# A change to a kernel

A Trainium2 kernel in Tile. Each change is traced through the code before it is run; then its result is given, and at the end why.

## The inputs

From the reference program:

~~~python
D_MODEL = 1024
BATCH = 1
SEQ = 2048
DEPTH = 1
DEC_BATCH = 1
DEC_SEQ = 256
PAST_LEN = 128
D_PLE = 256
CHUNK = 64
N_DIR = 2
EPS = 1e-6
GLA_HEADS = 4
GLA_KEY = D_MODEL // 2
GLA_VAL = D_MODEL
GLA_DK = GLA_KEY // GLA_HEADS
GLA_DV = GLA_VAL // GLA_HEADS
GLA_RANK = 16
GLA_TAU = 16.0
SSD_WIDTH = D_MODEL
SSD_HEADDIM = 64
SSD_HEADS = SSD_WIDTH // SSD_HEADDIM
SSD_GROUPS = 4
SSD_HPG = SSD_HEADS // SSD_GROUPS
SSD_STATE = 128
SSD_CONV = 5
SSD_XBC = SSD_WIDTH + 2 * SSD_GROUPS * SSD_STATE
MIX_WIDTH = GLA_VAL + SSD_WIDTH
SPLIT_SIZES = (GLA_KEY, GLA_KEY, GLA_VAL, GLA_VAL, N_DIR * GLA_RANK,
               SSD_WIDTH, SSD_XBC, N_DIR * SSD_HEADS)
IN_WIDTH = (2 * GLA_KEY + 2 * GLA_VAL + N_DIR * GLA_RANK
            + SSD_WIDTH + SSD_XBC + N_DIR * SSD_HEADS)
kernel_name = "hybrid_gla_ssd_parallel_encoder"
_drawn_inputs = setup_inputs
def setup_inputs(seed: int = 0) -> dict:
    key = jax.random.key(seed)
    ks = jax.random.split(key, 24)
    nrm = jax.random.normal
    f32 = jnp.float32
    dt0 = jnp.exp(jax.random.uniform(ks[12], (DEPTH, N_DIR, SSD_HEADS), f32,
                                     float(np.log(1e-3)), float(np.log(1e-1))))
    return {
        "x_prompt": nrm(ks[0], (BATCH, SEQ, D_MODEL), f32),
        "x_sample": nrm(ks[1], (DEC_BATCH, DEC_SEQ, D_MODEL), f32),
        "p_prompt": nrm(ks[2], (DEPTH, BATCH, SEQ, D_PLE), f32),
        "p_sample": nrm(ks[3], (DEPTH, DEC_BATCH, DEC_SEQ, D_PLE), f32),
        "norm_g": 1.0 + 0.02 * nrm(ks[4], (DEPTH, D_MODEL), f32),
        "w_in": nrm(ks[5], (DEPTH, D_MODEL, IN_WIDTH), f32) * D_MODEL ** -0.5,
        "w_gla_gate": nrm(ks[6], (DEPTH, N_DIR, GLA_RANK, GLA_KEY), f32) * GLA_RANK ** -0.5,
        "b_gla_gate": 0.1 * nrm(ks[7], (DEPTH, N_DIR, GLA_KEY), f32),
        "gla_onorm_g": 1.0 + 0.02 * nrm(ks[8], (DEPTH, GLA_DV), f32),
        "conv_w": nrm(ks[9], (DEPTH, SSD_CONV, SSD_XBC), f32) * SSD_CONV ** -0.5,
        "conv_b": 0.02 * nrm(ks[10], (DEPTH, SSD_XBC), f32),
        "dt_bias": dt0 + jnp.log(-jnp.expm1(-dt0)),
        "a_log": jnp.log(jax.random.uniform(ks[11], (DEPTH, N_DIR, SSD_HEADS), f32, 1.0, 16.0)),
        "d_skip": 1.0 + 0.1 * nrm(ks[13], (DEPTH, SSD_HEADS), f32),
        "ssd_norm_g": 1.0 + 0.02 * nrm(ks[14], (DEPTH, SSD_WIDTH), f32),
        "w_out": nrm(ks[15], (DEPTH, MIX_WIDTH, D_MODEL), f32) * MIX_WIDTH ** -0.5,
        "w_ple_gate": nrm(ks[16], (DEPTH, D_MODEL, D_MODEL), f32) * D_MODEL ** -0.5,
        "w_ple_proj": nrm(ks[17], (DEPTH, D_PLE, D_MODEL), f32) * D_PLE ** -0.5,
        "ple_norm_g": 1.0 + 0.02 * nrm(ks[18], (DEPTH, D_MODEL), f32),
        "final_norm_g": 1.0 + 0.02 * nrm(ks[19], (D_MODEL,), f32),
    }
def setup_inputs(seed=0):
    import zlib
    import numpy as np
    out = dict(_drawn_inputs(seed))
    spreads = {}
    factors = {'norm_g': 2.942,
     'b_gla_gate': 4.23,
     'gla_onorm_g': 23.759,
     'conv_b': 20.976,
     'ssd_norm_g': 42.888,
     'ple_norm_g': 200.0,
     'final_norm_g': 22.763,
     'd_skip': 63.655}
    for name, (base, spread) in spreads.items():
        noise = np.random.default_rng([zlib.crc32(name.encode()), seed]).standard_normal(out[name].shape)
        drawn = base * np.exp(spread * noise) if base else spread * noise
        out[name] = __import__('jax').numpy.asarray(drawn.astype(out[name].dtype))
    for name, factor in factors.items():
        out[name] = (out[name] * factor).astype(out[name].dtype)
    return out
~~~

## The kernel

This version passes the check below. Parts that the changes do not touch are left out, as marked.

~~~python
import math
from contextlib import ExitStack
import concourse.bass as bass
import concourse.tile as tile
from concourse import mybir
from concourse._compat import with_exitstack
F32 = mybir.dt.float32
F32R = mybir.dt.float32r
AF = mybir.ActivationFunctionType
ALU = mybir.AluOpType
PSUM = bass.MemoryType.PSUM
DRAM = bass.MemoryType.DRAM
P = 128
T = 256
C = 128
NBP, NBS = 8, 1
NB = NBP + NBS
NT = NB * T
KT = 8
NH = 4
EPS = 1e-6
TAU = 16.0
QS = 128 ** -0.5
CLAMP = -40.0 * TAU
@with_exitstack
def hybrid(ctx, tc, xT, pT, wsec, wsmall, wlast, wproj, wgate, bgate, norm_g, gla_g,
           conv_w, conv_b, dt_bias, a_log, d_skip, ssd_g, ple_g, fin_g, levels, out):
    nc = tc.nc
    ve, sc, po, te, sy = nc.vector, nc.scalar, nc.gpsimd, nc.tensor, nc.sync
    const = ctx.enter_context(tc.tile_pool(name="const", bufs=1))
    dram = ctx.enter_context(tc.tile_pool(name="scratch", bufs=1, space=DRAM))
    wpool = ctx.enter_context(tc.tile_pool(name="wpool", bufs=1))
    upool = ctx.enter_context(tc.tile_pool(name="upool", bufs=1))
    pp = ctx.enter_context(tc.tile_pool(name="pp", bufs=1, space=PSUM))
    def bank(tag, shape, name):
        return pp.tile(shape, F32, name=name, tag=tag, bufs=3 if tag == "pj" else 5)
    uD = [dram.tile([P, KT, T], F32, name=f"uD{b}") for b in range(NB)]
    lrD = [dram.tile([96, T], F32, name=f"lrD{b}") for b in range(NB)]
    laD = [dram.tile([NH, P, 2, T], F32, name=f"laD{b}") for b in range(NB)]
    fbD = [dram.tile([32, T], F32, name=f"fbD{b}") for b in range(NB)]
    ebD = [dram.tile([32, T], F32, name=f"ebD{b}") for b in range(NB)]
    mixD = [dram.tile([8, P, 2, T], F32, name=f"mixD{b}") for b in range(NB)]
    ssD = [dram.tile([8, 1, T], F32, name=f"ssD{b}") for b in range(NB)]
    zD = [dram.tile([P, 2, T], F32, name=f"zD{b}") for b in range(NB)]
    UD = [[dram.tile([P, 2, T], F32, name=f"UD{b}_{q}") for q in range(2)] for b in range(NB)]
    SbD = [dram.tile([2, P, T], F32, name=f"SbD{b}") for b in range(NB)]
    hD = [dram.tile([P, KT, T], F32, name=f"hD{b}") for b in range(NB)]
    h1D = [dram.tile([P, KT, T], F32, name=f"h1D{b}") for b in range(NB)]
    ident = const.tile([P, P], F32, name="ident")
    po.memset(ident, 0.0)
    po.affine_select(out=ident, in_=ident, compare_op=ALU.not_equal, fill=1.0, base=0,
                     pattern=[[-1, P]], channel_multiplier=1)
    ones = const.tile([P, P], F32, name="ones")
    ve.memset(ones, 1.0)
    mask = const.tile([P, 2, C], F32, name="mask")
    po.memset(mask, 0.0)
    po.affine_select(out=mask[:, 0, :], in_=mask[:, 0, :], compare_op=ALU.is_gt, fill=1.0, base=0,
                     pattern=[[-1, C]], channel_multiplier=1)
    po.affine_select(out=mask[:, 1, :], in_=mask[:, 1, :], compare_op=ALU.is_ge, fill=1.0, base=0,
                     pattern=[[1, C]], channel_multiplier=-1)
    floor = const.tile([P, C], F32, name="floor")
    ve.memset(floor, CLAMP)
    zero = const.tile([P, C], F32, name="zero")
    ve.memset(zero, 0.0)
    fmin = const.tile([P, 2], F32, name="fmin")
    ve.memset(fmin, 0.0)
    eps = const.tile([P, 1], F32, name="eps")
    ve.memset(eps, EPS)
    eps4 = const.tile([P, 1], F32, name="eps4")
    ve.memset(eps4, 4.0 * EPS)
    def vec(name, src, shape, scale=None):
        t = const.tile(shape, F32, name=name)
        sy.dma_start(t, src)
        if scale is not None:
            ve.tensor_scalar(t, t, scale, None, ALU.mult)
        return t
# ... lines 77 to 81 left out
    cw = vec("cw", conv_w, [P, 16, 5], 0.5)
    cb = vec("cb", conv_b, [P, 16], 0.5)
    bg = vec("bg", bgate, [P, 2, NH])
    dsk = vec("dsk", d_skip, [P, KT])
    dtb = vec("dtb", dt_bias, [32, 1])
    alog = vec("alog", a_log, [32, 1])
    aneg = const.tile([32, 1], F32, name="aneg")
    sc.activation(aneg, alog, AF.Exp)
    ve.tensor_scalar(aneg, aneg, -1.0, None, ALU.mult)
    dirm = const.tile([32, 2], F32, name="dirm")
    po.memset(dirm, 1.0)
    po.affine_select(out=dirm[:, 0:1], in_=dirm[:, 0:1], compare_op=ALU.is_ge, fill=0.0, base=15,
                     pattern=[[0, 1]], channel_multiplier=-1)
    po.affine_select(out=dirm[:, 1:2], in_=dirm[:, 1:2], compare_op=ALU.is_ge, fill=0.0, base=-16,
                     pattern=[[0, 1]], channel_multiplier=1)
    tm = const.tile([P, 2 * NB, 96], F32, name="tm")
    def split(raw, hi, lo, hi_eng, lo_eng):
        copy(hi_eng, hi, raw)
        lo_eng.tensor_tensor(lo, raw, hi.bitcast(F32), ALU.subtract)
    def copy(eng, dst, src):
        if eng is sc:
            sc.activation(dst, src, AF.Copy)
        else:
            eng.tensor_copy(dst, src)
    def walloc(tag, shape, name, bufs, dt):
        return wpool.tile(shape, dt, name=name, tag=tag, bufs=bufs)
    def load_w(src, tag, alloc=None):
        halves = []
        for kh in range(2):
            raw = upool.tile([P, 4, T], F32, name=f"wr_{tag}_{kh}", tag="uraw", bufs=2)
            sy.dma_start(raw, src[kh])
            hi, lo = ((alloc or walloc)(f"w{q}", [P, 4, T], f"w{q}_{tag}_{kh}", 8, F32R) for q in ("h", "l"))
            split(raw, hi, lo, sc, ve)
            halves.append((hi, lo))
        return halves
    def new_u(name):
        return [tuple(upool.tile([P, 4, T], F32R, name=f"{name}_{q}{kh}", tag=f"u{q}", bufs=3)
                      for q in ("h", "l")) for kh in range(2)]
    def load_u(src, name, hi_eng):
        u = new_u(name)
        for kh in range(2):
            raw = upool.tile([P, 4, T], F32, name=f"{name}_r{kh}", tag="uraw", bufs=2)
            sy.dma_start(raw, src[:, 4 * kh:4 * kh + 4, :])
            split(raw, u[kh][0], u[kh][1], hi_eng, po)
        return u
    def mm3(outs, lhs, rhs, ks=range(KT), start=True, stop=True):
        for k in ks:
            (lh, ll), (rh, rl) = lhs(k), rhs(k)
            te.matmul(outs, lhsT=lh, rhs=rh, start=start and k == ks[0], stop=False, skip_group_check=True)
            te.matmul(outs, lhsT=lh, rhs=rl, start=False, stop=False, skip_group_check=True)
            te.matmul(outs, lhsT=ll, rhs=rh, start=False, stop=stop and k == ks[-1], skip_group_check=True)
    def mm3_bank(ps, lhs, rhs):
        for kh in range(2):
            for f in range(2):
                mm3(ps[:, f, :], lhs(f), rhs(f), range(4 * kh, 4 * kh + 4), kh == 0 and f == 0, kh == 1)
    def wcols(w, f):
        return lambda k: tuple(t[:, k % 4, f * P:(f + 1) * P] for t in w[k // 4])
    def wfull(w):
        return lambda k: tuple(t[:, k % 4, :] for t in w[k // 4])
    def ucols(u, c=None):
        if c is None:
            return lambda k: tuple(t[:, k % 4, :] for t in u[k // 4])
        return lambda k: tuple(t[:, k % 4, c * C:(c + 1) * C] for t in u[k // 4])
    def proj_f(w, u, name):
        ps = bank("pj", [P, 2, T], name)
        mm3_bank(ps, lambda f: wcols(w, f), lambda f: ucols(u))
        return ps
    def proj_t(w, u, name):
        ps = bank("pj", [P, 2, T], name)
        mm3_bank(ps, lambda c: ucols(u, c), lambda c: wfull(w))
        return ps
    def rstd(ss, r, n, e):
        sc.activation(r, ss, AF.Sqrt, bias=e[:, 0:1], scale=1.0 / n)
        ve.reciprocal(r, r)
    def sum_k(sq, s, eng):
        eng.tensor_tensor(sq[:, 0:4, :], sq[:, 0:4, :], sq[:, 4:8, :], ALU.add)
        eng.tensor_tensor(sq[:, 0:2, :], sq[:, 0:2, :], sq[:, 2:4, :], ALU.add)
        eng.tensor_tensor(s, sq[:, 0, :], sq[:, 1, :], ALU.add)
    def mix_block(b, half, r, name):
        u = new_u(name)
        for kh in range(2):
            raw = upool.tile([P, 4, T], F32, name=f"{name}_r{kh}", tag="uraw", bufs=2)
            sy.dma_start(raw.rearrange("p (s f) t -> p s f t", s=2),
                         mixD[b][4 * half + 2 * kh:4 * half + 2 * kh + 2].rearrange("s p f t -> p s f t"))
            for k in range(4):
                kk = 4 * kh + k
                g = g_gla[:, kk % 2:kk % 2 + 1] if half == 0 else g_ssd[:, kk:kk + 1]
                rr = r[:, kk // 2, :] if half == 0 else r[:, 0, :]
                ve.scalar_tensor_tensor(raw[:, k, :], raw[:, k, :], g, rr, ALU.mult, ALU.mult)
            split(raw, u[kh][0], u[kh][1], sc, po)
        return u
    def seq_edges(b):
        return b in (0, NBP), b in (NBP - 1, NB - 1)
    with ExitStack() as mctx:
        mp = mctx.enter_context(tc.tile_pool(name="mix", bufs=1))
        bufs = {"t4k": 5, "t2k": 11, "t1k": 6, "y1": 10, "qd": 10, "ac": 10, "U": 2, "S": 3, "xr": 2, "xc": 2, "ad": 3,
                "wg": 1, "tot": 2}
        def tmp(tag, shape, name, dt=F32):
            return mp.tile(shape, dt, name=name, tag=tag, bufs=bufs[tag])
        wsm = []
        raw = tmp("t2k", [P, KT, 64], "wsm_raw")
        sy.dma_start(raw, wsmall)
        for q in ("h", "l"):
            wsm.append(tmp("t2k", [P, KT, 64], f"wsm_{q}", F32R))
        split(raw, wsm[0], wsm[1], ve, ve)
        def prep(b):
            nm = f"p{b}"
            xs, sums = [], []
            for kh in range(2):
                x = tmp("xr", [P, 4, T], f"{nm}x{kh}")
                sy.dma_start(x, xT[b][:, 4 * kh:4 * kh + 4, :])
                sq = tmp("t4k", [P, 4, T], f"{nm}sq{kh}")
                sc.activation(sq, x, AF.Square)
                s = tmp("t1k", [P, T], f"{nm}s{kh}")
                po.tensor_tensor(sq[:, 0:2, :], sq[:, 0:2, :], sq[:, 2:4, :], ALU.add)
                po.tensor_tensor(s, sq[:, 0, :], sq[:, 1, :], ALU.add)
                xs.append(x)
                sums.append(s)
            ps = bank("pm", [P, T], nm + "ps")
            for kh in range(2):
                te.matmul(ps, lhsT=ones, rhs=sums[kh], start=(kh == 0), stop=(kh == 1))
            r = tmp("t1k", [P, T], nm + "r")
            sc.activation(r, ps, AF.Ln, bias=eps[:, 0:1], scale=1.0 / 1024.0)
            sc.activation(r, r, AF.Exp, scale=-0.5)
            u = new_u(nm + "u")
            for kh in range(2):
                x = xs[kh]
                for k in range(4):
                    ve.scalar_tensor_tensor(x[:, k, :], x[:, k, :], g_in[:, 4 * kh + k:4 * kh + k + 1], r, ALU.mult,
# ... lines 211 to 214 left out
        def prep_small(b, u):
            nm = f"g{b}"
            ps = bank("pj", [64, T], nm + "ps")
            mm3(ps, lambda k: (wsm[0][:, k, :], wsm[1][:, k, :]), ucols(u))
            lr = tmp("t1k", [96, T], nm + "lr", F32R)
            sc.activation(lr[32:64], ps[32:64], AF.Copy)
            sc.activation(lr[64:96], ps[32:64], AF.Copy)
            ve.tensor_tensor(lr[0:32], ps[32:64], lr[32:64].bitcast(F32), ALU.subtract)
            sy.dma_start(lrD[b], lr.bitcast(F32))
            dts = tmp("t4k", [32, 4, T], nm + "dt")
            xd, ed, fw, tl = (dts[:, k, :] for k in range(4))
            ve.tensor_scalar(xd, ps[0:32], dtb[:, 0:1], None, ALU.add)
            sc.activation(ed, xd, AF.Abs)
            sc.activation(ed, ed, AF.Exp, scale=-1.0)
            sc.activation(ed, ed, AF.Ln, bias=1.0)
            ve.scalar_tensor_tensor(ed, xd, 0.0, ed, ALU.max, ALU.add)
            st = tmp("t1k", [96, T], nm + "st")
            po.tensor_copy(st[32:64], ed)
            ad = xd
            ve.tensor_scalar(ad, ed, aneg[:, 0:1], None, ALU.mult)
            for c in range(2):
                cs = slice(c * C, (c + 1) * C)
                ve.tensor_tensor_scan(fw[:, cs], ad[:, cs], zero[0:32], 0.0, ALU.add, ALU.add)
                rev = lambda t: bass.AP(t.tensor, t[:, c * C + C - 1:c * C + C].offset, [list(t.ap[0]), [-1, C]])
                ve.tensor_tensor_scan(rev(tl), rev(ad), zero[0:32], 0.0, ALU.add, ALU.add)
            ve.tensor_scalar(tl, tl, dirm[:, 1:2], None, ALU.mult)
            ve.scalar_tensor_tensor(st[0:32], fw, dirm[:, 0:1], tl, ALU.mult, ALU.add)
            sy.dma_start(fbD[b], st[0:32])
            for c in range(2):
                cs = slice(c * C, (c + 1) * C)
                sc.activation(tl[:, cs], st[0:32, cs], AF.Exp, scale=-1.0, bias=fw[:, c * C + C - 1:c * C + C])
            ve.tensor_tensor(st[64:96], tl, ed, ALU.mult)
            ex = fw
            sc.activation(ex, st[0:32], AF.Exp)
            sy.dma_start(ebD[b], ex)
            pt = bank("pm", [P, 2, 96], nm + "pt")
            for c in range(2):
                te.transpose(pt[:, c, :], st[:, c * C:(c + 1) * C], ident[0:96, 0:96])
            ve.tensor_copy(tm[:, 2 * b:2 * b + 2, :], pt)
        class Sec:
            def __init__(self, i):
                self.i, self.kind, self.h = i, "gs"[i % 2], i // 2
                self.d1 = i % 2
                self.y1, self.qd, self.ac = {}, {}, {}
                self.S = {0: None, 1: None}
                self.E, self.xr, self.xc, self.a, self.zz = {}, {}, {}, {}, {}
                self.y1done = set()
                self.finished = False
                self.ms = self.h if self.kind == "g" else NH + self.h
                self.order = list(range(NB)) if self.d1 == 0 else list(range(NB - 1, -1, -1))
        def chunks(d):
            return (0, 1) if d == 0 else (1, 0)
        def fresh(d, b, c):
            first, last = seq_edges(b)
            return (first and c == 0) if d == 0 else (last and c == 1)
        def storage(s, b):
            nm = f"s{s.i}b{b}"
            s.y1[b] = tmp("y1", [P, 2, 2, C], nm + "y1")
            s.qd[b] = tmp("qd", [P, T], nm + "qd")
            s.ac[b] = tmp("ac", [P, 2, 4], nm + "ac")
        def state_step(s, d, b, c, a, U, nm, eng):
            old = None if fresh(d, b, c) else s.S[d]
            S = tmp("S", [P, T], nm)
            if old is None:
                copy(eng, S, U)
            elif s.kind == "g":
                ve.scalar_tensor_tensor(S, old, a, U, ALU.mult, ALU.add)
            else:
                eng.tensor_tensor(S.rearrange("p (r e) -> p r e", e=64), old.rearrange("p (r e) -> p r e", e=64),
                                  a.unsqueeze(2).to_broadcast([P, 4, 64]), ALU.mult)
                eng.tensor_tensor(S, S, U, ALU.add)
            s.S[d] = S
        def chunk_sums(cm, la, bound, op):
            for c in range(2):
                cs = slice(c * C, (c + 1) * C)
                ve.tensor_tensor_scan(cm[:, 0, cs], la[:, 0, cs], bound, 0.0, ALU.add, op)
                rev = lambda t: bass.AP(t.tensor, t[:, 1, c * C + C - 1:c * C + C].offset, [list(t.ap[0]), [-1, C]])
                ve.tensor_tensor_scan(rev(cm), rev(la), bound, 0.0, ALU.add, op)
        def gate_weights(h):
            raw = tmp("t1k", [96, 2, P], f"wgr{h}")
            po.memset(raw, 0.0)
            for q in range(3):
                for d in range(2):
                    sy.dma_start(raw[32 * q + 16 * d:32 * q + 16 * d + 16, d, :], wgate[d][:, h * P:(h + 1) * P])
            wg = tmp("wg", [96, 2, P], f"wg{h}", F32R)
            ve.tensor_copy(wg, raw)
            ve.tensor_tensor(wg[64:96], raw[64:96], wg[64:96].bitcast(F32), ALU.subtract)
            return wg
        def gla_decay(s, b, wg):
            nm = f"s{s.i}b{b}d"
            lr = tmp("t1k", [96, T], nm + "lr", F32R)
            sy.dma_start(lr.bitcast(F32), lrD[b])
            pg = bank("pm", [P, 2, T], nm + "pg")
            e = tmp("t2k", [P, 2, T], nm + "e")
            m = tmp("t2k", [P, 2, T], nm + "m")
            for d in range(2):
                bias = bg[:, d, s.h:s.h + 1]
                te.matmul(pg[:, d, :], lhsT=wg[:, d, :], rhs=lr, start=True, stop=True)
                sc.activation(e[:, d, :], pg[:, d, :], AF.Abs, bias=bias)
                ve.tensor_scalar(m[:, d, :], pg[:, d, :], bias, 0.0, ALU.add, ALU.min)
            sc.activation(e, e, AF.Exp, scale=-1.0)
            sc.activation(e, e, AF.Ln, bias=1.0)
            po.tensor_tensor(m, m, e, ALU.subtract)
            sy.dma_start(laD[b][s.h], m)
            cm = e
# ... lines 320 to 322 left out
            E = tmp("t2k", [P, 2, T], nm + "E")
# ... lines 324 to 326 left out
        def gla_qk(s, b, pq):
# ... lines 328 to 335 left out
            kt = En
            ve.tensor_tensor(kt, pq[:, 1, :].unsqueeze(1).to_broadcast([P, 2, T]), En, ALU.mult)
            kh = tmp("t2k", [P, 2, T], nm + "kh")
            acol = lambda d, c: E[:, d, c * C + (C - 1) * (1 - d):c * C + (C - 1) * (1 - d) + 1]
            for d in range(2):
                for c in range(2):
                    ve.tensor_scalar(kh[:, d, c * C:(c + 1) * C], kt[:, d, c * C:(c + 1) * C], acol(d, c), None, ALU.mult)
            for c in range(2):
                ve.tensor_copy(s.ac[b][:, c, 0:1], acol(d2, c))
                ve.tensor_copy(s.ac[b][:, c, 1:2], acol(d1, c))
            s.E[b] = (qt, q1, kt, kh)
        def gla_first(s):
            d1, d2 = s.d1, 1 - s.d1
            for b in s.order:
                while b not in s.a:
                    yield
                nm = f"s{s.i}b{b}f"
                v = s.a[b]
                qt, q1, kt, kh = s.E.pop(b)
                pa = bank("pm", [P, 2, 2, C], nm + "pa")
                for c in range(2):
                    for d in range(2):
                        cs = slice(c * C, (c + 1) * C)
                        te.matmul(pa[:, c, d, :], lhsT=kt[:, d, cs], rhs=qt[d][:, cs], start=True, stop=True,
                                  skip_group_check=True)
                am = tmp("t2k", [P, 2, 2, C], nm + "am")
                ve.tensor_tensor(am, pa, mask.unsqueeze(1).to_broadcast([P, 2, 2, C]), ALU.mult)
                att = tmp("t1k", [P, 2, C], nm + "att")
                po.tensor_tensor(att, am[:, :, 0, :], am[:, :, 1, :], ALU.add)
                pt = bank("pm", [P, 2, 2, C], nm + "pt")
# ... lines 366 to 368 left out
                kT = tmp("t2k", [P, 2, 2, C], nm + "kT")
                sc.activation(kT, pt, AF.Copy)
                yield
                py = bank("pm", [P, 2, 2, C], nm + "py")
                U = tmp("U", [P, 2, T], nm + "U")
                for c in chunks(d1):
                    cs = slice(c * C, (c + 1) * C)
                    pu = bank("pm", [P, 2, T], f"{nm}pu{c}")
                    for d in (d1, d2):
                        te.matmul(pu[:, d, :], lhsT=kT[:, d, c, :], rhs=v[:, c, :], start=True, stop=True,
                                  skip_group_check=True)
                    inter = not fresh(d1, b, c)
                    for f in range(2):
                        te.matmul(py[:, c, f, :], lhsT=v[:, c, f * P:(f + 1) * P], rhs=att[:, c, :], start=True,
                                  stop=not inter, skip_group_check=True)
                        if inter:
                            te.matmul(py[:, c, f, :], lhsT=s.S[d1][:, f * P:(f + 1) * P], rhs=q1[:, cs], start=False,
                                      stop=True, skip_group_check=True)
                    state_step(s, d1, b, c, s.ac[b][:, c, 1:2], pu[:, d1, :], f"{nm}S{c}", ve)
                    sc.activation(U[:, c, :], pu[:, d2, :], AF.Copy)
                    if c == chunks(d1)[1]:
                        sc.activation(s.y1[b], py, AF.Copy)
                        sy.dma_start(UD[b][s.i % 2], U)
                        s.y1done.add(b)
                    yield
        def ssd_raw(s, b, j, ps):
            if j == 0:
                s.xr[b] = tmp("xr", [P, 4, T + 4], f"xr{s.i}_{b}")
            xr = s.xr[b]
            sc.activation(xr[:, 2 * j:2 * j + 2, 2:T + 2], ps, AF.Copy)
            if j == 0:
                return
            first, last = seq_edges(b)
            if first:
                po.memset(xr[:, :, 0:2], 0.0)
            if last:
                po.memset(xr[:, :, T + 2:T + 4], 0.0)
            else:
                po.tensor_copy(xr[:, :, T + 2:T + 4], s.xr[b + 1][:, :, 2:4])
                po.tensor_copy(s.xr[b + 1][:, :, 0:2], xr[:, :, T:T + 2])
                ssd_conv(s, b + 1)
            if first:
                ssd_conv(s, b)
        def ssd_conv(s, b):
            nm = f"s{s.i}b{b}c"
            xr, g = s.xr[b], s.h
            storage(s, b)
            cc = tmp("t4k", [P, 4, T], nm + "cc")
            for f in range(4):
                t = 2 * g + f if f < 2 else 8 + 4 * (f - 2) + g
                sc.activation(cc[:, f, :], xr[:, f, 0:T], AF.Identity, scale=cw[:, t, 0:1], bias=cb[:, t:t + 1])
                for k in range(1, 5):
                    ve.scalar_tensor_tensor(cc[:, f, :], xr[:, f, k:k + T], cw[:, t, k:k + 1], cc[:, f, :],
                                            ALU.mult, ALU.add)
            th = tmp("t4k", [P, 4, T], nm + "th")
            sc.activation(th, cc, AF.Tanh)
            xc = tmp("xc", [P, 3, T], nm + "xc")
            ve.scalar_tensor_tensor(xc, th[:, 0:3, :], 1.0, cc[:, 0:3, :], ALU.add, ALU.mult)
            ve.scalar_tensor_tensor(s.qd[b], th[:, 3, :], 1.0, cc[:, 3, :], ALU.add, ALU.mult)
            y1 = s.y1[b].rearrange("p c f i -> p f c i")
            for f in range(2):
                ve.tensor_scalar(y1[:, f], xc[:, f, :].rearrange("p (c i) -> p c i", c=2),
                                 dsk[:, 2 * g + f:2 * g + f + 1], None, ALU.mult)
            s.xc[b] = xc
        def ebc(d, g, b, nm):
            t = tmp("t2k", [P, 2, T], nm)
            src = ebD[b]
            for hh in range(2):
                sy.dma_start(t[64 * hh:64 * hh + 64],
                             bass.AP(src.tensor, src.offset + (16 * d + 4 * g + hh) * T, [[0, 64], [2 * T, 2], [1, T]]))
            return t
        def ssd_first_a(s):
            g = s.h
            for b in s.order:
                while b not in s.xc:
                    yield
                nm = f"s{s.i}b{b}f"
                xc = s.xc[b]
                Bf, Cf = xc[:, 2, :], s.qd[b]
                pcb = bank("pm", [P, 2, C], nm + "pcb")
                pxt = bank("pm", [P, 2, 2, C], nm + "pxt")
                pbt = bank("pm", [P, 2, C], nm + "pbt")
                for c in range(2):
                    cs = slice(c * C, (c + 1) * C)
                    te.matmul(pcb[:, c, :], lhsT=Bf[:, cs], rhs=Cf[:, cs], start=True, stop=True, skip_group_check=True)
                for c in range(2):
                    cs = slice(c * C, (c + 1) * C)
                    for f in range(2):
                        te.transpose(pxt[:, c, f, :], xc[:, f, cs], ident)
                    te.transpose(pbt[:, c, :], Bf[:, cs], ident)
                cbm = tmp("t2k", [P, 2, 2, C], nm + "cbm")
                ve.tensor_tensor(cbm, pcb.unsqueeze(2).to_broadcast([P, 2, 2, C]),
                                 mask.unsqueeze(1).to_broadcast([P, 2, 2, C]), ALU.mult)
                xt = tmp("t2k", [P, 2, T], nm + "xt")
                sc.activation(xt, pxt.rearrange("p c f e -> p c (f e)"), AF.Copy)
                xh = []
                for d in range(2):
                    t = tmp("t2k", [P, 2, T], f"{nm}xh{d}")
                    w = tm[:, 2 * b:2 * b + 2, 64 + 16 * d + 4 * g:64 + 16 * d + 4 * g + 4]
                    ve.tensor_tensor(t.rearrange("p c (r e) -> p c r e", e=64),
                                     pxt.rearrange("p c f (r e) -> p c (f r) e", e=64),
                                     w.unsqueeze(3).to_broadcast([P, 2, 4, 64]), ALU.mult)
                    xh.append(t)
                bt = tmp("t1k", [P, 2, C], nm + "bt")
                sc.activation(bt, pbt, AF.Copy)
                src = fbD[b]
                ad = tmp("ad", [P, 2, 2, 4], nm + "ad")
                Gs = {}
                for c in chunks(s.d1):
                    fb = tmp("t4k", [P, 2, 4, C], f"{nm}fb{c}")
                    for d in range(2):
                        sy.dma_start(fb[:, d], bass.AP(src.tensor, src.offset + (16 * d + 4 * g) * T + c * C,
                                                       [[0, P], [T, 4], [1, C]]))
                    sc.activation(ad[:, 0, c, :], fb[:, 0, :, C - 1], AF.Exp)
                    sc.activation(ad[:, 1, c, :], fb[:, 1, :, 0], AF.Exp)
                    ch = 2 * b + c
                    col = lambda k, d, r: tm[:, ch, 32 * k + 16 * d + 4 * g + r:32 * k + 16 * d + 4 * g + r + 1]
                    sg = tmp("t2k", [P, 4, C], f"{nm}sg{c}")
                    for r in range(4):
                        ve.tensor_scalar(sg[:, r, :], fb[:, 0, r, :], col(0, 0, r), None, ALU.subtract)
                        ve.scalar_tensor_tensor(sg[:, r, :], fb[:, 1, r, :], col(0, 1, r), sg[:, r, :], ALU.subtract,
                                                ALU.min)
                    sc.activation(sg, sg, AF.Exp)
                    G = tmp("t2k", [P, 4, C], f"{nm}G{c}")
                    for r in range(4):
                        sc.activation(G[:, r, :], cbm[:, c, 1, :], AF.Copy, scale=col(1, 1, r))
                        ve.scalar_tensor_tensor(G[:, r, :], cbm[:, c, 0, :], col(1, 0, r), G[:, r, :], ALU.mult, ALU.add)
                    po.tensor_tensor(G, G, sg, ALU.mult)
                    Gs[c] = G
                ve.tensor_copy(s.ac[b], ad[:, 1 - s.d1])
                s.a[b] = (xt, xh, bt, Gs, ad)
                yield
                yield
                yield
        def ssd_first_b(s):
            d1, d2, g = s.d1, 1 - s.d1, s.h
            for b in s.order:
                while b not in s.a:
                    yield
                yield
                nm = f"s{s.i}b{b}g"
                xt, xh, bt, Gs, ad = s.a.pop(b)
                Cf = s.qd[b]
                py = bank("pm", [P, 2, 2, C], nm + "py")
                pi = None
                if not all(fresh(d1, b, c) for c in range(2)):
                    pi = bank("pm", [P, 2, 2, C], nm + "pi")
                    e1 = ebc(d1, g, b, nm + "e1")
                U = tmp("U", [P, 2, T], nm + "U")
                for c in chunks(d1):
                    cs = slice(c * C, (c + 1) * C)
                    pu = bank("pm", [P, 2, T], f"{nm}pu{c}")
                    for d in (d1, d2):
                        te.matmul(pu[:, d, :], lhsT=bt[:, c, :], rhs=xh[d][:, c, :], start=True, stop=True,
                                  skip_group_check=True)
                    for r in range(4):
                        te.matmul(py[64 * (r % 2):64 * (r % 2) + 64, c, r // 2, :], lhsT=xt[:, c, 64 * r:64 * r + 64],
                                  rhs=Gs[c][:, r, :], start=True, stop=True, skip_group_check=True)
                    if not fresh(d1, b, c):
                        for f in range(2):
                            te.matmul(pi[:, c, f, :], lhsT=s.S[d1][:, f * P:(f + 1) * P], rhs=Cf[:, cs], start=True,
                                      stop=True, skip_group_check=True)
                    state_step(s, d1, b, c, ad[:, d1, c, :], pu[:, d1, :], f"{nm}S{c}", ve)
                    sc.activation(U[:, c, :], pu[:, d2, :], AF.Copy)
                    if c == chunks(d1)[0]:
                        yield
                sy.dma_start(UD[b][s.i % 2], U)
                y1 = s.y1[b]
                for c in range(2):
                    if not fresh(d1, b, c):
                        t = tmp("t1k", [P, 2, C], f"{nm}t{c}")
                        ve.tensor_tensor(t, pi[:, c], e1.rearrange("p f (c i) -> p c f i", c=2)[:, c], ALU.mult)
                        po.tensor_tensor(y1[:, c], y1[:, c], t, ALU.add)
                ve.tensor_tensor(y1, py, y1, ALU.add)
                s.y1done.add(b)
                yield
        def final(s):
            d2 = 1 - s.d1
            for b in reversed(s.order):
                while b not in s.zz or b not in s.y1done:
                    yield
                nm = f"s{s.i}b{b}l"
                U = tmp("U", [P, 2, T], nm + "U")
                sy.dma_start(U, UD[b][s.i % 2])
                pf = None if all(fresh(d2, b, c) for c in range(2)) else bank("pm", [P, 2, 2, C], nm + "pf")
                e2 = ebc(d2, s.h, b, nm + "e2") if s.kind == "s" else None
                o = tmp("t2k", [P, 2, T], nm + "o")
                ov = o.rearrange("p f (c i) -> p c f i", c=2)
                y1 = s.y1[b]
                for c in chunks(d2):
                    cs = slice(c * C, (c + 1) * C)
                    if not fresh(d2, b, c):
                        for f in range(2):
                            te.matmul(pf[:, c, f, :], lhsT=s.S[d2][:, f * P:(f + 1) * P], rhs=s.qd[b][:, cs], start=True,
                                      stop=True, skip_group_check=True)
                    a = s.ac[b][:, c, 0:1] if s.kind == "g" else s.ac[b][:, c, :]
# ... lines 565 to 577 left out
            s.finished = True
        def emit(nm, kind, b, ms, o, zz):
            w = tmp("t2k", [P, 2, T], nm + "w")
            po.tensor_tensor(w, o, zz, ALU.mult)
# ... lines 582 to 585 left out
            def late():
                ps = bank("pm", [P, T], nm + "ps")
                te.matmul(ps, lhsT=ones, rhs=sq[:, 0, :], start=True, stop=True)
                row = tmp("t1k", [1, T], nm + "row")
                sc.activation(row, ps[0:1, :], AF.Copy)
                sy.dma_start(ssD[b][ms], row)
            return late
        def gate_z(pz, nm):
            th = tmp("t2k", [P, 2, T], nm + "th")
            sc.activation(th, pz, AF.Tanh, scale=0.5)
            zz = tmp("t2k", [P, 2, T], nm + "zz")
            ve.scalar_tensor_tensor(zz, th, 1.0, pz, ALU.add, ALU.mult)
            return zz
        workers, later = [], []
        def tick():
            for x in list(later):
                x[0] -= 1
                if x[0] <= 0:
                    later.remove(x)
                    x[1]()
            for w in list(workers):
                if next(w, "end") == "end":
                    workers.remove(w)
# ... lines 609 to 611 left out
        def get_w(n):
            if n not in pairs:
                pairs[n] = load_w(wsec[n], f"n{n}")
            return pairs[n]
        secs = [Sec(i) for i in range(8)]
        for i, s in enumerate(secs):
# ... lines 618 to 629 left out
            for n, b in enumerate(s.order):
# ... lines 631 to 636 left out
                for g, (wn, what) in enumerate(need(i)):
# ... lines 638 to 646 left out
                    elif s.kind == "g":
                        pv = proj_t(get_w(wn), u, f"pv{i}_{b}")
                        v = tmp("t2k", [P, 2, T], f"v{i}_{b}")
                        sc.activation(v, pv, AF.Copy)
                        s.a[b] = v
                    else:
                        ssd_raw(s, b, 0 if what == "a" else 1, proj_f(get_w(wn), u, f"px{what}{i}_{b}"))
                    if g == 0:
                        if after is not None:
                            if i == 0:
                                u_next = prep(after)
                            else:
                                u_next = load_u(uD[after], f"u{i}_{after}", hi_eng)
                            if s.kind == "g" and i > 0:
# ... lines 661 to 677 left out
        def exact_att(nm, att, q, k, cm, cs, lv):
# ... lines 679 to 681 left out
            B = C // 2
            for l in range(7):
                n = C // (2 * B)
                ex = tmp("t1k", [P, 2, C], f"{nm}ex{l}")
                qe, ke = (ex[:, j].rearrange("p (n h b) -> p n h b", h=2, b=B) for j in range(2))
                cf, cb_ = (cm[:, d, cs].rearrange("p (n h b) -> p n h b", h=2, b=B) for d in range(2))
                rf = cf[:, :, 0, B - 1:B].to_broadcast([P, n, B])
                rb = cb_[:, :, 1, 0:1].to_broadcast([P, n, B])
                ve.tensor_tensor(qe[:, :, 1, :], cf[:, :, 1, :], rf, ALU.subtract)
                ve.tensor_tensor(qe[:, :, 0, :], cb_[:, :, 0, :], rb, ALU.subtract)
                ve.tensor_tensor(ke[:, :, 0, :], rf, cf[:, :, 0, :], ALU.subtract)
                ve.tensor_tensor(ke[:, :, 1, :], rb, cb_[:, :, 1, :], ALU.subtract)
                sc.activation(ex, ex, AF.Exp, scale=1.0 / TAU)
                ve.tensor_tensor(ex[:, 0], ex[:, 0], q[:, cs], ALU.mult)
                ve.tensor_tensor(ex[:, 1], ex[:, 1], k[:, cs], ALU.mult)
                pa = bank("pm", [P, C], f"{nm}pa{l}")
                te.matmul(pa, lhsT=ex[:, 1], rhs=ex[:, 0], start=True, stop=True)
                am = tmp("t1k", [P, C], f"{nm}am{l}")
                ve.tensor_tensor(am, pa, lv[:, l, :], ALU.mult)
                ve.tensor_tensor(att, att, am, ALU.add)
                B //= 2
        def gla_exact(h):
            nm = "x"
            w = {}
            for n, key in enumerate(("qk", "v", "z")):
                w[key] = []
                for kh in range(2):
                    t = (tmp("t4k", [P, 4, T], f"{nm}w{key}{kh}") if n < 2 else
                         upool.tile([P, 4, T], F32, name=f"{nm}w{key}{kh}", tag="uh", bufs=3))
                    sy.dma_start(t, wsec[6 * h + n, kh])
                    w[key].append(t)
            lv = tmp("t4k", [P, 7, C], nm + "lv")
            sy.dma_start(lv, levels)
            def load(b, tag):
                u = [upool.tile([P, 4, T], F32, name=f"{nm}{tag}{b}{kh}", tag="ul", bufs=3) for kh in range(2)]
                for kh in range(2):
                    sy.dma_start(u[kh], uD[b][:, 4 * kh:4 * kh + 4, :])
                return u
            def px_f(dst, key, f, u):
                for k in range(KT):
                    te.matmul(dst, lhsT=w[key][k // 4][:, k % 4, f * P:(f + 1) * P], rhs=u[k // 4][:, k % 4, :],
                              start=(k == 0), stop=(k == KT - 1), skip_group_check=True)
            def kv(b, u, tag):
                ps = bank("pj", [P, 2, T], f"{nm}{tag}pk{b}")
                px_f(ps[:, 1, :], "qk", 1, u)
                pv = bank("pj", [P, 2, T], f"{nm}{tag}pv{b}")
                for c in range(2):
                    for k in range(KT):
                        te.matmul(pv[:, c, :], lhsT=u[k // 4][:, k % 4, c * C:(c + 1) * C],
                                  rhs=w["v"][k // 4][:, k % 4, :], start=(k == 0), stop=(k == KT - 1),
                                  skip_group_check=True)
                v = tmp("t2k", [P, 2, T], f"{nm}{tag}v{b}")
                sc.activation(v, pv, AF.Copy)
                return ps, v
            def decays(b, tag):
                la = tmp("t2k", [P, 2, T], f"{nm}{tag}la{b}")
                sy.dma_start(la, laD[b][h])
                cm = tmp("t2k", [P, 2, T], f"{nm}{tag}cm{b}")
                chunk_sums(cm, la, zero, ALU.min)
                return cm
            def update(b, c, d, cm, k, v, S, tag):
                n = f"{nm}{tag}{b}{c}"
                e = c * C + (C - 1) * (1 - d)
                tot = tmp("tot", [P, 2], n + "tot")
                ve.tensor_scalar(tot[:, 0:1], cm[:, d, e:e + 1], 1.0 / TAU, None, ALU.mult)
                sc.activation(tot[:, 1:2], tot[:, 0:1], AF.Exp)
                kh = tmp("t1k", [P, C], n + "kh")
                sc.activation(kh, cm[:, d, c * C:(c + 1) * C], AF.Exp, scale=-1.0 / TAU, bias=tot[:, 0:1])
                ve.tensor_tensor(kh, kh, k[:, c * C:(c + 1) * C], ALU.mult)
                pt = bank("pm", [P, C], n + "pt")
                te.transpose(pt, kh, ident)
                kT = tmp("t1k", [P, C], n + "kT")
                sc.activation(kT, pt, AF.Copy)
                pu = bank("pm", [P, T], n + "pu")
                te.matmul(pu, lhsT=kT, rhs=v[:, c, :], start=True, stop=True)
# ... lines 757 to 759 left out
            def state0(n):
                S = tmp("S", [P, T], n)
                ve.memset(S, 0.0)
                return S
            for b in range(NB - 1, -1, -1):
                u = load(b, "a")
                pk, v = kv(b, u, "a")
                k = tmp("t1k", [P, T], f"{nm}ak{b}")
                sc.activation(k, pk[:, 1, :], AF.Copy)
                cm = decays(b, "a")
                for c in (1, 0):
                    if fresh(1, b, c):
                        S = state0(f"{nm}aS0{b}")
                    sy.dma_start(SbD[b][c], S)
                    S = update(b, c, 1, cm, k, v, S, "a")
            for b in range(NB):
# ... lines 776 to 791 left out
                for c in range(2):
                    cs = slice(c * C, (c + 1) * C)
                    if fresh(0, b, c):
                        S = state0(f"{nm}bS0{b}")
# ... lines 796 to 808 left out
                    S = update(b, c, 0, cm, k, v, S, "b")
# ... lines 810 to 812 left out
        ind = const.tile([P, 2], F32, name="ind")
# ... lines 814 to 816 left out
        cnt = const.tile([1, 2], F32, name="cnt")
        ve.tensor_copy(cnt, pn)
        ve.tensor_tensor(cnt[:, 0:1], cnt[:, 0:1], cnt[:, 1:2], ALU.add)
        flag = const.tile([1, 1], mybir.dt.int32, name="flag")
# ... lines 821 to 825 left out
        def gla_mix(b):
            r = tmp("t4k", [P, 4, T], f"rg{b}")
            for h in range(NH):
                src = ssD[b][h]
                sy.dma_start(r[:, h, :], bass.AP(src.tensor, src.offset, [[0, P], [1, T]]))
            rstd(r, r, 256.0, eps)
            return mix_block(b, 0, r, f"mg{b}")
# ... lines 833 to 850 left out
    with ExitStack() as lctx:
        lp = lctx.enter_context(tc.tile_pool(name="last", bufs=1))
        def tmp(tag, shape, name, bufs, dt=F32):
            return lp.tile(shape, dt, name=name, tag=tag, bufs=bufs)
        def ssd_mix(b):
            nm = f"o{b}"
            rs = tmp("t4k", [P, 4, T], nm + "rs", 1)
            for g in range(4):
                src = ssD[b][4 + g]
                sy.dma_start(rs[:, g, :], bass.AP(src.tensor, src.offset, [[0, P], [1, T]]))
            po.tensor_tensor(rs[:, 0:2, :], rs[:, 0:2, :], rs[:, 2:4, :], ALU.add)
            po.tensor_tensor(rs[:, 0, :], rs[:, 0, :], rs[:, 1, :], ALU.add)
            rr = tmp("t1k", [P, 1, T], nm + "rr", 4)
            rstd(rs[:, 0, :], rr[:, 0, :], 1024.0, eps4)
            return mix_block(b, 1, rr, nm + "ms")
# ... lines 866 to 877 left out
    with ExitStack() as lctx:
        lp = lctx.enter_context(tc.tile_pool(name="last2", bufs=1))
# ... lines 880 to 912 left out
        def embed_norm(b, acc):
            nm = f"l{b}"
            pe = bank("pm", [P, T], nm + "pe")
            for f in range(2):
                te.matmul(pe, lhsT=ones, rhs=acc[:, f, :], start=(f == 0), stop=(f == 1))
            re = tmp("t1k", [P, T], nm + "re", 4)
            rstd(pe, re, 1024.0, eps)
            return re
        def finish(b, h, acc):
            nm = f"l{b}"
            pf = bank("pm", [P, T], nm + "pf")
            for f in range(2):
                te.matmul(pf, lhsT=ones, rhs=acc[:, f, :], start=(f == 0), stop=(f == 1))
            rf = tmp("t1k", [P, T], nm + "rf", 4)
            rstd(pf, rf, 1024.0, eps)
            for k in range(KT):
                ve.scalar_tensor_tensor(h[:, k, :], h[:, k, :], g_fin[:, k:k + 1], rf, ALU.mult, ALU.mult)
            sy.dma_start(out[b], h)
# ... lines 931 to 962 left out
    def feat_major(m):
        return np.ascontiguousarray(m.reshape(NB, T, -1, P).transpose(0, 3, 2, 1))
    def cols(w):
        k, m = w.shape
        return w.reshape(k // 512, 4, P, m // T, T).transpose(3, 0, 2, 1, 4)
    def pervec(v):
        return np.ascontiguousarray(v.reshape(-1, P).T)
# ... lines 970 to 1001 left out
def _build(shapes):
    import concourse.bacc as _bacc
    nc = _bacc.Bacc("TRN2", target_bir_lowering=False, num_devices=1)
    args = [nc.dram_tensor(n, s, F32, kind="ExternalInput").ap() for n, s in shapes.items()]
    args.append(nc.dram_tensor("out", (NB, P, KT, T), F32, kind="ExternalOutput").ap())
    with tile.TileContext(nc) as tc:
        hybrid(tc, *args)
    return nc
def kernel(**inputs):
    import numpy as np
    from concourse.bass_utils import run_bass_kernel_spmd as _run
    arrays = _layout(inputs)
    nc = _build({n: v.shape for n, v in arrays.items()})
    r = _run(nc, [arrays], core_ids=[0])
    y = np.asarray(r.results[0]["out"]).transpose(0, 3, 2, 1).reshape(NT, 1024)
    return (np.ascontiguousarray(y[:NBP * T])[None], np.ascontiguousarray(y[NBP * T:])[None])
~~~

## The check

Each version is built for the chip and then run in the instruction-level simulator with its race detector on. The run must end, and the outputs must be finite and agree with the reference within bounds. A version can fail by a data race, a semaphore race, a deadlock, NaN or inf, wrong values, a read of memory that it has not written, or a refusal by the build. The simulator fills memory that was never written with NaN and refuses most reads of bytes that still belong to an earlier tile. Tile gives a tile its slot at its first write; tiles of one tag take their slots in the order in which the code first writes them, while other ready work may be reordered; a deadlock over slots is found when the kernel is built. The race detector takes semaphore waits and drains, with what follows from them, as order. Queue order serves between TensorE's matmuls and transposes, except in the row-tile case below; on another engine it does not order a compute instruction's write after an earlier compute instruction's read, whatever the distance. It also counts as data races, when nothing orders them, two engines on one PSUM bank and 32-partition quadrant, reads included; two matmuls from different row tiles of one tiling mode into one bank and quadrant; and two Pool instructions in which different Q7 cores both read or both write the same 16 partitions, the cores being counted from each operand's start partition. A wait on an engine's compute instruction covers its earlier compute instructions. Most reads of SBUF or PSUM bytes last written under another tensor's name are refused, padding included.

## Change 1, to the kernel above

~~~diff
--- before.py
+++ after.py
@@ -257,7 +257,7 @@
                 self.d1 = i % 2
                 self.y1, self.qd, self.ac = {}, {}, {}
                 self.S = {0: None, 1: None}
-                self.E, self.xr, self.xc, self.a, self.zz = {}, {}, {}, {}, {}
+                self.E, self.xr, self.xs, self.xc, self.a, self.zz = {}, {}, {}, {}, {}, {}
                 self.y1done = set()
                 self.finished = False
                 self.ms = self.h if self.kind == "g" else NH + self.h
@@ -394,42 +394,52 @@
         def ssd_raw(s, b, j, ps):
             if j == 0:
                 s.xr[b] = tmp("xr", [P, 4, T + 4], f"xr{s.i}_{b}")
-            xr = s.xr[b]
-            sc.activation(xr[:, 2 * j:2 * j + 2, 2:T + 2], ps, AF.Copy)
-            if j == 0:
-                return
+            xr, js = s.xr[b], slice(2 * j, 2 * j + 2)
+            sc.activation(xr[:, js, 2:T + 2], ps, AF.Copy)
             first, last = seq_edges(b)
             if first:
-                po.memset(xr[:, :, 0:2], 0.0)
+                po.memset(xr[:, js, 0:2], 0.0)
             if last:
-                po.memset(xr[:, :, T + 2:T + 4], 0.0)
+                po.memset(xr[:, js, T + 2:T + 4], 0.0)
             else:
-                po.tensor_copy(xr[:, :, T + 2:T + 4], s.xr[b + 1][:, :, 2:4])
-                po.tensor_copy(s.xr[b + 1][:, :, 0:2], xr[:, :, T:T + 2])
-                ssd_conv(s, b + 1)
+                ve.tensor_copy(xr[:, js, T + 2:T + 4], s.xr[b + 1][:, js, 2:4])
+                ve.tensor_copy(s.xr[b + 1][:, js, 0:2], xr[:, js, T:T + 2])
+                ssd_conv(s, b + 1, j)
             if first:
-                ssd_conv(s, b)
-        def ssd_conv(s, b):
-            nm = f"s{s.i}b{b}c"
+                ssd_conv(s, b, j)
+        def ssd_conv(s, b, j):
+            nm = f"s{s.i}b{b}c{j}"
             xr, g = s.xr[b], s.h
-            storage(s, b)
-            cc = tmp("t4k", [P, 4, T], nm + "cc")
-            for f in range(4):
-                t = 2 * g + f if f < 2 else 8 + 4 * (f - 2) + g
-                sc.activation(cc[:, f, :], xr[:, f, 0:T], AF.Identity, scale=cw[:, t, 0:1], bias=cb[:, t:t + 1])
-                for k in range(1, 5):
-                    ve.scalar_tensor_tensor(cc[:, f, :], xr[:, f, k:k + T], cw[:, t, k:k + 1], cc[:, f, :],
+            if j == 0:
+                storage(s, b)
+            cc = tmp("t2k", [P, 2, T], nm + "cc")
+            c4 = tmp("t2k", [P, 2, T], nm + "c4")
+            tiles = (2 * g, 2 * g + 1) if j == 0 else (8 + g, 12 + g)
+            for f, t in enumerate(tiles):
+                x = xr[:, 2 * j + f]
+                sc.activation(cc[:, f, :], x[:, 0:T], AF.Identity, scale=cw[:, t, 0:1], bias=cb[:, t:t + 1])
+                sc.activation(c4[:, f, :], x[:, 4:T + 4], AF.Copy, scale=cw[:, t, 4:5])
+            for f, t in enumerate(tiles):
+                for k in range(1, 4):
+                    ve.scalar_tensor_tensor(cc[:, f, :], xr[:, 2 * j + f, k:k + T], cw[:, t, k:k + 1], cc[:, f, :],
                                             ALU.mult, ALU.add)
-            th = tmp("t4k", [P, 4, T], nm + "th")
+            po.tensor_tensor(cc, cc, c4, ALU.add)
+            th = c4
             sc.activation(th, cc, AF.Tanh)
-            xc = tmp("xc", [P, 3, T], nm + "xc")
-            ve.scalar_tensor_tensor(xc, th[:, 0:3, :], 1.0, cc[:, 0:3, :], ALU.add, ALU.mult)
-            ve.scalar_tensor_tensor(s.qd[b], th[:, 3, :], 1.0, cc[:, 3, :], ALU.add, ALU.mult)
-            y1 = s.y1[b].rearrange("p c f i -> p f c i")
-            for f in range(2):
-                ve.tensor_scalar(y1[:, f], xc[:, f, :].rearrange("p (c i) -> p c i", c=2),
-                                 dsk[:, 2 * g + f:2 * g + f + 1], None, ALU.mult)
-            s.xc[b] = xc
+            def gate():
+                if j == 0:
+                    xc = s.xs[b] = tmp("xc", [P, 3, T], nm + "xc")
+                    ve.scalar_tensor_tensor(xc[:, 0:2], th, 1.0, cc, ALU.add, ALU.mult)
+                    y1 = s.y1[b].rearrange("p c f i -> p f c i")
+                    for f in range(2):
+                        ve.tensor_scalar(y1[:, f], xc[:, f, :].rearrange("p (c i) -> p c i", c=2),
+                                         dsk[:, 2 * g + f:2 * g + f + 1], None, ALU.mult)
+                else:
+                    xc = s.xs[b]
+                    ve.scalar_tensor_tensor(xc[:, 2, :], th[:, 0, :], 1.0, cc[:, 0, :], ALU.add, ALU.mult)
+                    ve.scalar_tensor_tensor(s.qd[b], th[:, 1, :], 1.0, cc[:, 1, :], ALU.add, ALU.mult)
+                    s.xc[b] = xc
+            later.append([1, gate])
         def ebc(d, g, b, nm):
             t = tmp("t2k", [P, 2, T], nm)
             src = ebD[b]
@@ -471,6 +481,7 @@
                     xh.append(t)
                 bt = tmp("t1k", [P, 2, C], nm + "bt")
                 sc.activation(bt, pbt, AF.Copy)
+                yield
                 src = fbD[b]
                 ad = tmp("ad", [P, 2, 2, 4], nm + "ad")
                 Gs = {}
@@ -484,8 +495,9 @@
                     ch = 2 * b + c
                     col = lambda k, d, r: tm[:, ch, 32 * k + 16 * d + 4 * g + r:32 * k + 16 * d + 4 * g + r + 1]
                     sg = tmp("t2k", [P, 4, C], f"{nm}sg{c}")
+                    cum = tm[:, ch, 4 * g:4 * g + 4].unsqueeze(2).to_broadcast([P, 4, C])
+                    po.tensor_tensor(sg, fb[:, 0], cum, ALU.subtract)
                     for r in range(4):
-                        ve.tensor_scalar(sg[:, r, :], fb[:, 0, r, :], col(0, 0, r), None, ALU.subtract)
                         ve.scalar_tensor_tensor(sg[:, r, :], fb[:, 1, r, :], col(0, 1, r), sg[:, r, :], ALU.subtract,
                                                 ALU.min)
                     sc.activation(sg, sg, AF.Exp)
@@ -495,10 +507,10 @@
                         ve.scalar_tensor_tensor(G[:, r, :], cbm[:, c, 0, :], col(1, 0, r), G[:, r, :], ALU.mult, ALU.add)
                     po.tensor_tensor(G, G, sg, ALU.mult)
                     Gs[c] = G
+                    if c == chunks(s.d1)[0]:
+                        yield
                 ve.tensor_copy(s.ac[b], ad[:, 1 - s.d1])
                 s.a[b] = (xt, xh, bt, Gs, ad)
-                yield
-                yield
                 yield
         def ssd_first_b(s):
             d1, d2, g = s.d1, 1 - s.d1, s.h
~~~

### Trace

**Step 1. Hunks in order.**
- `Sec.__init__` gains the Python dict `self.xs`.
- `ssd_raw` does halos and convolution per half `js` of the four `xr` rows. Halo copies move from Pool to VectorE.
- `ssd_conv(s, b, j)` calls `storage` at `j == 0`. `cc` and `c4` are `t2k` [P,2,T] where `t4k` [P,4,T] tiles stood. Tap 4 goes to ScalarE, its addition to Pool, and the gating into `gate`, queued on `later`. Tag `xc` is touched there.
- `ssd_first_a`: a `yield` after `bt`.
- `sg` starts with one Pool subtraction with a broadcast of `tm`.
- A `yield` after the first chunk; two of the three closing yields go.

**Step 2. Does each half have its halo before its convolution?** SSD sections have odd `i`, so `d1 = 1` and `order` is 8, 7, ..., 0.
- First trip, b=8: `first` and `last` both hold. For j=0, rows 0:2 get interior 2:258, zeros at 0:2 and 258:260, then `ssd_conv(s, 8, 0)`. For j=1, rows 2:4 get the same.
- b=7: only `last`; right pads are zeroed and no convolution runs.
- Middle, b=6, j=0: `xr[6][:,0:2,258:260]` comes from `xr[7][:,0:2,2:4]`, and `xr[7][:,0:2,0:2]` from `xr[6][:,0:2,256:258]`, both interior and written. Then `ssd_conv(s, 7, 0)` reads rows 0 and 1, columns 0 to 259. j=1 repeats it on rows 2 and 3.
- Last, b=0: left zeros, copies with block 1, then convolutions of 1 and 0.

Row `2*j+f` never leaves `js`, so every byte read is written under `xr`.

**Step 3. Is `xr` still enough with two buffers?** `xr[b]` is first written at step b, j=0. It needs the slot of `xr[b+2]`, whose last reader is `ssd_conv(s, b+2, 1)`, at step b+1, j=1, at the latest. Only `gate` is delayed, and `gate` reads `cc` and `th`, never `xr`. The release point is therefore still earlier in the code.

**Step 4. Is the convolution the same sum?** For j=0 `tiles` is `(2g, 2g+1)`, and for j=1 `(8+g, 12+g)`. The old formula gives 8+g for f=2 and 12+g for f=3, so they agree. Tap 0 plus bias is the Identity activation, taps 1 to 3 are `range(1, 4)`, and tap 4 is `c4` over `x[:, 4:T + 4]`. `po.tensor_tensor(cc, cc, c4, ALU.add)` completes it. `th = c4` is then overwritten by Tanh. That write comes after Pool's read of `c4`, on another engine, and Tile's tracked write-after-read supplies the wait. All Pool operands here are SBUF tiles, and a per-partition pointer scale on an activation is what the ScalarE page of the Trainium skill describes.

**Step 5. Does `gate` see the right variables, and in order?** `j`, `b`, `cc`, `th`, `g` and `nm` belong to one call of `ssd_conv`, so a later call does not rebind them. `tick` walks `list(later)` in append order and decrements 1 to 0, so a gate runs at the next tick, ahead of the workers. Gate (b,0) is appended before gate (b,1); in the same tick or separate ones, `s.xs[b]` exists when j=1 reads it. `later.remove(x)` compares lists containing distinct closures, so it removes the right entry.

Rows 0:2 of `xc` are written by gate 0, row 2 and `qd` by gate 1, and only then is `s.xc[b]` set. `ssd_first_a` waits on `while b not in s.xc`. No reader sees an unwritten row.

**Step 6. `xc`, `y1` and `qd` slots.** `xc` has two. At b=0 the gates for j=0 first write `xc[1]` and then `xc[0]`. `xc[0]` needs the slot of `xc[2]`, whose last readers are the matmuls, transposes and Bf uses before the first yield of block 2. `s.xc[2]` was set during step b=1's gates, and a waiting `ssd_first_a` emits that part in the same tick. `y1` has ten: the ninth new one needs eight finals of the previous section, which do not depend on this section's convolution. The body of `final` is partly left out.

**Step 7. Pool subtraction.** `cum` is `tm[:, ch, 4g:4g+4]` stretched to [P,4,C]; `col(0, 0, r)` was column `4g+r`. Values and shape agree with `fb[:, 0]`. All operands start at partition 0, so each Q7 core keeps its own 16 partitions. `tm` is written by VectorE in `prep_small`, and Tile tracks that edge.

**Step 8. Yields and PSUM.** `pcb`, `pxt` and `pbt` are all read into `cbm`, `xt`, `xh` and `bt` before the first new yield, so no bank is held across it by `ssd_first_a`. `col` uses `ch` of the current iteration and the in-loop yield comes after `Gs[c] = G`. A block still takes three ticks, but `s.a[b]` is set two ticks later.

**Step 9. Can `t2k`, eleven slots, lock?** If block n's first part is at tick 0, `s.a[n]` is set at tick 2, `ssd_first_b` runs chunks at ticks 3 and 4, and block n+1's first part falls at tick 3. Worker order a before b gives, at tick 3: `xt`, two `xh`, two `G` of n (5), then `cbm`, `xt`, two `xh` of n+1 (9), then `e1` (10). The first `G` dies in tick 3, leaving 9. At tick 4 `sg` and `G` make 11. A pending `zz`, `o` or `w` of the earlier section, or two convolutions at b=0 (four tiles), can push the code-order count above 11.

Is that a cycle? The old holders `xt`, `xh`, `G` and `e1` are freed by chunk-0 matmuls and the product with `pi`. These need PSUM banks and `t1k`, not a new `t2k` tile. They may be scheduled ahead of the blocked write. Likewise `cc` and `c4` are freed by VectorE writes to `xc` and `qd`. No printed dependency leads from a holder back to the blocked tile. The tick placement and `final` are partly left out, so the exact peak cannot be formed.

**Step 10. Other tags.** `t4k` loses the convolution tiles and keeps only `fb` from this path. `ad` has three slots for at most two live blocks. `bt` in `t1k` now overlaps with its successor, two of six, and the other `t1k` tiles here are short-lived. Slot sizes are unchanged.

**Step 11. Forecast.** Halos, taps, indices and closure order all close. The riskiest new access is gate 1's write into `s.xs[b]` and its read of `cc`/`th` across a tick, closed by the append order in `tick` and the late `s.xc[b] = xc`. The remaining doubt is a slot deadlock on `t2k` from the overlapped blocks, possible but with no cycle shown. The forecast is a pass.

Verdict before the run: it passes the check (chance of passing: 70 in 100).

### Result

The version deadlocked.

~~~text
DeadlockException: Deadlock detected!
Tile s1b0ac_5479 (needed by I-6241, InstTensorCopy from kernel.py::512) is waiting for a slot of tag 'ac' of pool 'mix' (bufs=10); all of that tag's slots are held by s1b1ac_5462, s1b2ac_5086, s1b3ac_4747, s1b4ac_4408, s1b5ac_4046, s1b6ac_3713, s1b7ac_3437, s1b8ac_2899, s2b0ac_5862, s2b1ac_6205.
Tile s3b7ffb0_9347 (needed by I-9348, InstDMACopy from kernel.py::491) is waiting for a slot of tag 't4k' of pool 'mix' (bufs=5); all of that tag's slots are held by s1b0ffb0_6219, s1b0ffb1_6101, s3b7ffb1_9235, s3b8ffb0_8794, s3b8ffb1_8709.
Tile s2b0fam_6000 (needed by I-6001, InstTensorTensor from kernel.py::362) is waiting for a slot of tag 't2k' of pool 'mix' (bufs=11); all of that tag's slots are held by s1b0fcbm_5966, s1b0fxh0_5970, s1b0fxh1_5972, s1b0fxt_5968, s1b1fxh0_5653, s1b1fxh1_5655, s1b1ge1_5978, s2b1dE_5764, s2b1dm_5747, v2_0_5953, z2_0zz_5729.
Tile pz2_2_6340 (needed by I-6341, InstMatmult from kernel.py::130) is waiting for a slot of tag 'pj' of pool 'pp' (bufs=3); all of that tag's slots are held by pq2_1_6154, pv2_1_6254, pz2_1_6011.
Tile u2_3_h1_6395 (needed by I-6403, InstTensorCopy from kernel.py::105) is waiting for a slot of tag 'uh' of pool 'upool' (bufs=3); all of that tag's slots are held by u2_2_h0_6064, u2_2_h1_6066, u2_3_h0_6393.
Tile u2_4_r1_6704 (needed by I-6705, InstDMACopy from kernel.py::124) is waiting for a slot of tag 'uraw' of pool 'upool' (bufs=2); all of that tag's slots are held by u2_3_r1_6401, u2_4_r0_6700.
If the tiles on a line above must be live at the same time, raise bufs= for their tag or give some of them another tag.
  line 1026, in kernel: nc = _build({n: v.shape for n, v in arrays.items()})
  line 1019, in _build: with tile.TileContext(nc) as tc:
~~~

## Trying a fix

Line `ac`: ten slots go to `s1b1ac` to `s1b8ac`, `s2b0ac` and `s2b1ac`; `s1b0ac` comes eleventh. `final` of section 1 starts at block 0, so none is freed. The two new yields in `ssd_first_a` put `ve.tensor_copy(s.ac[b], ...)` two ticks later, behind `gla_qk` of section 2. Line `t2k`: `s2b0fam` faces four tiles of s1b0 whose `sg` and `G` now follow it. `s1b1ge1` is freed by products into `t1k`, whose first writes follow `att`, which needs `am`; `s1b1fxh0` and `s1b1fxh1` likely wait on `pm` order likewise. More `ac` slots leave that cycle. A repair can emit copy, `sg` and `G` in the block's first tick, where they stood: move both yields behind `s.a[b]`. The other lines likely follow.

~~~diff
--- before.py
+++ after.py
@@ -482,5 +482,4 @@
                 bt = tmp("t1k", [P, 2, C], nm + "bt")
                 sc.activation(bt, pbt, AF.Copy)
-                yield
                 src = fbD[b]
                 ad = tmp("ad", [P, 2, 2, 4], nm + "ad")
@@ -508,8 +507,8 @@
                     po.tensor_tensor(G, G, sg, ALU.mult)
                     Gs[c] = G
-                    if c == chunks(s.d1)[0]:
-                        yield
                 ve.tensor_copy(s.ac[b], ad[:, 1 - s.d1])
                 s.a[b] = (xt, xh, bt, Gs, ad)
+                yield
+                yield
                 yield
         def ssd_first_b(s):
~~~

`s1b0ac` again precedes `s2b1ac` and takes the tenth slot, and blocks 1 and 0 no longer overlap in `t2k`. Section 2 then meets the tile order of the passing kernel. The halved convolution, the VectorE halos, `gate` and the Pool subtraction stay. The remaining risk is the convolution's two `t2k` tiles per call, four at block 0, beside the five tiles of a prepared block, and a race or value fault that the build stop hid. Chance of passing: 84 in 100.

The patched version passed the check.

The run confirms that with both yields behind `s.a[b]` the build orders everything and the check passes; it was not run on a chip. It does not test whether either yield alone was at fault. The patch cures the fault for the check and gives up one part of the change, the spreading of `ssd_first_a` over ticks. `ac` still has one slot beyond the nine of a section. Where the tries say likely, they rest on left-out lines.

## Why change 1 failed

A slot is given at first write, in code order within a tag, as the check states. `storage` only names `s.ac[b]`; the copy near the end of `ssd_first_a` opens the slot. Before the change no yield stood between the wait on `s.xc` and that copy, nor before `sg` and `G`, so the other section's writes could not slip in between. On `ac` the ring is closed: the copy for block 0 waits for a slot, and the slots of blocks 1 to 8 are freed by `final`, which takes block 0 first, carries its state on up to block 7, and first writes its `S` tiles for block 8 behind those of block 0 in tag order. On `t2k` the message and the printed lines point to a second ring, but the wait of `s1b1fxh0` and `s1b1fxh1` in it is inferred, so that more `ac` slots would have left a deadlock is likely and was not run.

On a chip. The build stops while the instructions are being ordered, so no program exists and nothing reaches a chip.

The trace in hindsight. No step visited the first write of `ac`. Step 8 saw that "`s.a[b]` is set two ticks later" but passed over the line just above it, which opens an `ac` slot. Step 10, "Other tags", skipped `ac`. The printed `"ac": 10`, nine blocks per section, the yields before the copy and `reversed(s.order)` would have shown a single spare slot and a copy that comes later. That section 2 was already two blocks in is known from the message, since the tick placement is left out of the print.

Step 9 reached the right kind of fault on `t2k` and dropped it: "No printed dependency leads from a holder back to the blocked tile." That was false for `cbm`: its last readers write `G`, a `t2k` tile of the same block, and after the new yields another section's `am` may stand ahead of it in tag order. Its sentence that the releases need "not a new `t2k` tile" fails for `xt` of a block whose `G` is not yet written, since the matmuls that free `xt` also read `Gs[c]`. It also did not ask whether the `t1k` tiles that the releases need stand behind `att`, which waits for `am`. Step 9 did note that the count could pass eleven. The patched version keeps eleven slots; it changes both the order of first writes and the overlap of the blocks, and the run does not separate the two.

To carry over. When a yield is added inside a worker, list every tile first written after it and recount that tag with the other workers' writes now ahead of it. Then check whether any holder is released without the delayed tile, above all where the consumer walks the blocks in reverse.
